# A change to a kernel

A Trainium2 kernel in raw Bass. Each change is traced through the code before it is run; then its result is given, and at the end why.

## The inputs

From the reference program:

~~~python
D_MODEL = 1024
BATCH = 1
SEQ = 256
DEPTH = 2
GRID_W = 64
CTX_LEN = 256
MLA_HEADS = 8
QK_NOPE = 64
QK_ROPE = 32
V_DIM = 64
Q_LORA = 256
KV_LORA = 128
Q_BLOCK = 128
ROPE_BASE = 10000.0
ATTN_SCALE = (QK_NOPE + QK_ROPE) ** -0.5
ATTN_W = MLA_HEADS * V_DIM
POOL_WINDOWS = (2, 4, 8, 16)
POOL_GROUPS = 4
POOL_W = D_MODEL // 2
POOL_GC = POOL_W // POOL_GROUPS
IN_W = Q_LORA + KV_LORA + QK_ROPE + POOL_W
IN_SPLITS = (Q_LORA, Q_LORA + KV_LORA, Q_LORA + KV_LORA + QK_ROPE)
MIX_W = ATTN_W + POOL_W
FNET_GROUPS = 4
FNET_GC = D_MODEL // FNET_GROUPS
D_FF_DENSE = 2816
N_EXPERTS = 8
TOP_K = 2
D_FF_EXPERT = 3584
N_EVEN = (DEPTH + 1) // 2
N_ODD = DEPTH // 2
EPS = 1e-6
kernel_name = "hybrid_mla_pool_fnet_moe_prefix_dit"
_drawn_inputs = setup_inputs
def setup_inputs(seed: int = 0) -> dict:
    key = jax.random.key(seed)
    ks = iter(jax.random.split(key, 32))
    D = D_MODEL
    HQ = MLA_HEADS * (QK_NOPE + QK_ROPE)
    HKV = MLA_HEADS * (QK_NOPE + V_DIM)
    def nrm(shape, scale):
        return jax.random.normal(next(ks), shape, jnp.float32) * scale
    return {
        "x": nrm((BATCH, SEQ, D), 1.0),
        "c": nrm((BATCH, D), 1.0),
        "ctx": nrm((BATCH, CTX_LEN, D), 1.0),
        "c_ctx": nrm((D,), 1.0),
        "ada_w": nrm((DEPTH, D, 6 * D), 0.5 * D ** -0.5),
        "ada_b": nrm((DEPTH, 6 * D), 0.02),
        "norm_mix_g": 1.0 + nrm((DEPTH, D), 0.02),
        "norm_ffn_g": 1.0 + nrm((DEPTH, D), 0.02),
        "mix_in_w": nrm((N_EVEN, D, IN_W), D ** -0.5),
        "cq_norm_g": 1.0 + nrm((N_EVEN, Q_LORA), 0.02),
        "ckv_norm_g": 1.0 + nrm((N_EVEN, KV_LORA), 0.02),
        "w_uq": nrm((N_EVEN, Q_LORA, HQ), Q_LORA ** -0.5),
        "w_ukv": nrm((N_EVEN, KV_LORA, HKV), KV_LORA ** -0.5),
        "pool_w": nrm((N_EVEN, POOL_GROUPS, POOL_GC, POOL_GC), POOL_GC ** -0.5),
        "pool_scale": 1.0 + nrm((N_EVEN, POOL_W), 0.02),
        "mix_out_w": nrm((N_EVEN, MIX_W, D), MIX_W ** -0.5),
        "ffn_w1": nrm((N_EVEN, D, D_FF_DENSE), D ** -0.5),
        "ffn_w3": nrm((N_EVEN, D, D_FF_DENSE), D ** -0.5),
        "ffn_w2": nrm((N_EVEN, D_FF_DENSE, D), D_FF_DENSE ** -0.5),
        "fnet_out_w": nrm((N_ODD, D, D), D ** -0.5),
        "router_w": nrm((N_ODD, D, N_EXPERTS), D ** -0.5),
        "moe_w1": nrm((N_ODD, N_EXPERTS, D, D_FF_EXPERT), D ** -0.5),
        "moe_w3": nrm((N_ODD, N_EXPERTS, D, D_FF_EXPERT), D ** -0.5),
        "moe_w2": nrm((N_ODD, N_EXPERTS, D_FF_EXPERT, D), D_FF_EXPERT ** -0.5),
        "final_g": 1.0 + nrm((D,), 0.02),
    }
def setup_inputs(seed=0):
    import zlib
    import numpy as np
    out = dict(_drawn_inputs(seed))
    spreads = {}
    factors = {'ctx': 4.238,
     'norm_mix_g': 6.921,
     'norm_ffn_g': 4.216,
     'cq_norm_g': 8.0,
     'ckv_norm_g': 8.0,
     'pool_scale': 6.458,
     'final_g': 2.851}
    for name, (base, spread) in spreads.items():
        noise = np.random.default_rng([zlib.crc32(name.encode()), seed]).standard_normal(out[name].shape)
        drawn = base * np.exp(spread * noise) if base else spread * noise
        out[name] = __import__('jax').numpy.asarray(drawn.astype(out[name].dtype))
    for name, factor in factors.items():
        out[name] = (out[name] * factor).astype(out[name].dtype)
    return out
~~~

## The kernel

This version passes the check below. Parts that the changes do not touch are left out, as marked.

~~~python
import math
from contextlib import ExitStack
import numpy as np
import concourse.bass as bass
from concourse import mybir
F32 = mybir.dt.float32
F32R = mybir.dt.float32r
I32 = mybir.dt.int32
ALU = mybir.AluOpType
ACT = mybir.ActivationFunctionType
AX_X = mybir.AxisListType.X
P = 128
D = 1024
KD = D // P
T = 256
TC = 256
TA = T + TC
GRID_W = 64
HEADS, NOPE, ROPE, VD = 8, 64, 32, 64
QK = NOPE + ROPE
Q_LORA, KV_LORA = 256, 128
WINDOWS = (2, 4, 8, 16)
NG = 4
GC = D // NG
HALF_GC = GC // 2 + 1
F_DENSE, F_EXPERT, EXPERTS = 2816, 3584, 8
# ... lines 27 to 30 left out
SCALE = float(QK) ** -0.5
EPS = 1e-6
CAP = 96
QUAD = 32
TRIPLES = CAP // QUAD
GROUP = 4
MAX_ROUNDS = -(-T // CAP)
# ... lines 38 to 40 left out
PIECE = 2048
RING = 14 * PIECE
FOURS = 4
STEPS = 12
# ... lines 45 to 48 left out
SPLITS_DENSE = 2
MIXER_BUFFERS = {"mixin": 3, "mixout": 4, "fnet": 3}
PRODUCTS = ((0, 0), (0, 1), (1, 0))
PAD = 8
PADDED = T + 2 * PAD
# ... lines 54 to 57 left out
    VEC[_name] = (_at, _at + _n)
    _at += _n
VECS = _at
# ... lines 61 to 67 stand in the diff
def dense_pieces():
    order = []
    for g in range(GROUPS):
        order += [("w1", g), ("w3", g)] + ([("w2", g - 1)] if g else [])
    return order + [("w2", GROUPS - 1)]
def expert_pieces():
    order = []
    for pair in range(3):
# ... lines 76 to 97 left out
def constants():
    con = np.zeros((P, CONS), np.float32)
    def put(name, a):
        con[:a.shape[0], CON[name][0]:CON[name][1]] = a
    put("ident", np.eye(P))
    put("mean", np.full((P, P), 1.0 / D))
    put("before", np.triu(np.ones((P, P)), 1))
    rot = np.zeros((QK, QK))
    half = ROPE // 4
    for b in (NOPE, NOPE + ROPE // 2):
        for j in range(half):
            rot[b + half + j, b + j] = -1.0
            rot[b + j, b + half + j] = 1.0
    put("rot", rot)
# ... lines 112 to 117 stand in the diff
    for e in range(EXPERTS):
        fold[e::QUAD, e] = 1.0
    put("fold", fold)
# ... lines 121 to 129 left out
    edge = np.ones((NG, 2, PAD))
    for g, w in enumerate(WINDOWS):
        count = np.clip(t - w // 2 + w, 0, T) - np.clip(t - w // 2, 0, T)
        edge[g] = w / np.stack([count[:PAD], count[-PAD:]])
    put("edge", np.tile(edge.reshape(1, -1), (P, 1)))
    c = np.arange(GC)
    a = 2.0 * np.pi * ((c[:, None] * c[None, :]) % GC) / GC
    half = np.concatenate([np.cos(a)[:, 0:HALF_GC], np.sin(a)[:, 0:HALF_GC]], axis=1)
# ... lines 138 to 145 left out
def build(nc, vec_d, con_d, rope_d, x_d, ctx_d, ada_d, mixa_d, mixb_d, attn_d, mixout_d, ffn_d,
          dft_d, fnet_d, router_d, moe_d, out_d):
    ctx = ExitStack()
    with ctx:
        def sb(name, cols, dt=F32):
            return ctx.enter_context(nc.sbuf_tensor(name, [P, cols], dt))
        def sem(name):
            return ctx.enter_context(nc.semaphore(name))
# ... lines 154 to 156 left out
        tail = nc.alloc_sbuf_tensor_at("tail", [P, 2816], F32, offset=ring_at + 4 * (RING + 11520))
# ... lines 158 to 161 left out
        ada = sb("ada", 2 * 96)
        moda = sb("moda", 5 * KD)
        rstd = sb("rstd", TA)
# ... lines 165 to 173 left out
        bank = [ctx.enter_context(nc.psum_tensor(f"bank{b}", [P, 512], F32)) for b in range(8)]
        def view(t, at, *dims):
            n = int(np.prod(dims))
            v = t[:, at:at + n]
            if len(dims) == 2:
                return v.rearrange("p (a b) -> p a b", a=dims[0])
            if len(dims) == 3:
                return v.rearrange("p (a b c) -> p a b c", a=dims[0], b=dims[1])
            return v
        def C(name):
            return con[:, CON[name][0]:CON[name][1]]
# ... lines 185 to 208 left out
        square_l = view(ring, scratch, KD, T)
# ... lines 210 to 214 left out
        w_ukv = view(work, 1536, 2, HEADS * VD)
        rope = view(work, 2560, 2, T)
# ... lines 217 to 223 stand in the diff
        logits_e = moe[:, 0:T]
        hiddenT = [view(moe, (n + 1) * TRIPLES * 2 * P, TRIPLES, 2 * P) for n in range(2)]
        assert TABLE == 32 and NG * PADDED == 1088
        slot_gate = small[:, 26:28]
        token_root = small[:, 240:242]
# ... lines 229 to 241 left out
        y_parts = [view(split, 4 * PIECE + n * D, D) for n in range(2)]
        spread = view(split, 4 * PIECE + 2 * D, 2, T)
        pick_group = view(split, 4 * PIECE + 2 * D + 2 * T, 2, GROUP * CAP)
        h_tok = [view(split, 2 * PIECE + n * 2 * D, 2, D) for n in range(2)]
        def plain(ap):
            return ap.bitcast(F32)
# ... lines 248 to 259 left out
        squared, mean_ready, root_ready = sem("squared"), sem("mean_ready"), sem("root_ready")
# ... lines 261 to 277 left out
        proj_ready, residual = sem("proj_ready"), sem("residual")
# ... lines 279 to 284 left out
        four_ready, four_high, four_low = sem("four_ready"), sem("four_high"), sem("four_low")
        logits_ready, logits_taken, logits_turned = sem("logits_ready"), sem("logits_taken"), sem("logits_turned")
# ... lines 287 to 297 stand in the diff
        sum_ready, sum_taken = sem("sum_ready"), sem("sum_taken")
        dve_step, pool_step = sem("dve_step"), sem("pool_step")
        out_ready, stored = sem("out_ready"), sem("stored")
        units, first_unit = [], {}
        def add(name, src, cols):
# ... lines 303 to 373 left out
        RUN_OF = {(part, u): n for n, (part, us, _, _) in enumerate(RUNS) for u in us}
        PREP = [("kr", 0)] + [("q", p) for p in range(4)] + [(kind, p) for p in range(4) for kind in ("rot", "k")] \
            + [("v", p) for p in range(4)]
        PREP_BY = ["act" if kind in ("q", "k", "v") else "dve" for kind, _ in PREP]
        NPREP = 6
# ... lines 379 to 384 stand in the diff
        ADA_TAKES = {2: 1.5, 8: 2, 10: 2.5}
        block = ctx.enter_context(nc.Block())
        @block.sync
        def _(sp):
# ... lines 389 to 422 left out
            sp.dma_start(view(ring, scratch + 13376, NG * P), attn_d[:, 2560:]).then_inc(pool_in, 16)
# ... lines 424 to 473 left out
            def link(ins):
                n_step[0] += 1
                ins.then_inc(pool_step, 1)
                pool.wait_ge(pool_step, n_step[0])
# ... lines 478 to 501 left out
        def _(act):
# ... lines 503 to 516 left out
            def per_token(b):
                return bank[b][:, 0:2 * P].rearrange("p (a b) -> p a b", a=2)[:, :, 0]
            def root(stage, source, out):
                act.wait_ge(mean_ready, stage + 1)
                nc.scalar.activation(out, source, ACT.Sqrt, bias=C("eps")).then_inc(root_ready, 1)
# ... lines 522 to 563 left out
            nc.scalar.activation(rstd[:, 0:T], bank[0][:, 0:T], ACT.Sqrt, bias=C("eps"),
                                 scale=float(D) / Q_LORA).then_inc(lora_root, 1)
            nc.scalar.activation(lora_sq[:, 1, :], bank[1][:, :], ACT.Sqrt, bias=C("eps"),
                                 scale=float(D) / KV_LORA).then_inc(lora_root, 1)
            for n, (kind, p) in enumerate(PREP):
# ... lines 569 to 572 left out
                if kind == "q":
                    nc.scalar.activation(queries[0:QK, 2 * p:2 * p + 2, :],
                                         b[0:QK, :].rearrange("p (a b) -> p a b", a=2), ACT.Copy).then_inc(prep_act, 1)
                elif kind == "k":
                    nc.scalar.activation(keys[0:NOPE, 2 * p, :], b[0:NOPE, :], ACT.Copy)
                    nc.scalar.activation(keys[0:NOPE, 2 * p + 1, :], b[NOPE:P, :], ACT.Copy).then_inc(prep_act, 1)
                else:
                    if p == 0:
                        act.wait_ge(pooled, NG)
                    nc.scalar.activation(values[:, p, :], b[:, :], ACT.Copy).then_inc(prep_act, 1)
                if (kind, p) == ("q", 3):
                    act.wait_ge(kr_roped, 1)
                    for hd in range(HEADS):
                        nc.scalar.activation(keys[NOPE:QK, hd, :], krT[NOPE:QK, :], ACT.Copy).then_inc(kr_spread, 1)
            act.wait_ge(pooled, NG)
            def turn_probs(n):
# ... lines 589 to 592 left out
                nc.scalar.activation(probsT[hd % 4][:, :, q * P:(q + 1) * P],
                                     bank[3 + n % 2][:, :].rearrange("p (a b) -> p a b", a=4), ACT.Copy).then_inc(probsT_taken, 1)
            for n in range(len(ITEMS)):
# ... lines 596 to 600 left out
                nc.scalar.activation(probs[:, n % 4, :], bank[n % 3][:, :], ACT.Exp, bias=small[:, 32 + n:33 + n],
                                     scale=SCALE, accum_out=small[:, 48 + n:49 + n]).then_inc(exp_ready, 1)
# ... lines 603 to 605 left out
            for g in range(NG):
                act.wait_ge(pool_ready, g // 2 + 1)
                nc.scalar.activation(mixed[0][:, NG + g, :], bank[3 + g // 2][:, (g % 2) * T:(g % 2) * T + T], ACT.Copy,
                                     scale=V("pool_scale")[:, g:g + 1]).then_inc(pool_high, 1)
            mixer_highs("mixout", MIXER_BUFFERS["mixout"])
            unit_wait(act, first_unit["ffn0"])
            act.wait_ge(mixer_used, first_piece["mixout"] + 5)
            nc.scalar.activation(high_d[:, 0, :], piece_view(0), ACT.Copy).then_inc(high_ready, 1)
            def squares(need):
                for k in range(KD):
                    act.wait_ge(residual, need + k + 1)
                    nc.scalar.activation(square_l[:, k, :], x[:, k, :], ACT.Square).then_inc(squared, 1)
            nc.scalar.activation(small[:, 242:243], C("eps"), ACT.Sqrt)
            squares(0)
            root(1, per_token(6), token_root)
            act.wait_ge(token_ready, 1)
            nc.scalar.activation(small[:, 243:244], C("eps"), ACT.Silu)
# ... lines 623 to 626 left out
            for q in range(1, len(DENSE)):
# ... lines 628 to 631 left out
                nc.scalar.activation(high_d[:, q % SPLITS_DENSE, :], piece_view(q), ACT.Copy).then_inc(high_ready, 1)
                done = q - SPLITS_DENSE
# ... lines 634 to 639 left out
                if done >= 0 and DENSE[done][0] == "w3":
# ... lines 641 to 644 left out
                    nc.scalar.activation(hidden_parts[g % 2][:, 0], hidden_tmp, ACT.Copy).then_inc(hidden_high, 1)
# ... lines 646 to 652 left out
            nc.scalar.activation(rows_parts[0][:, :, :, T:T + 1], dft_rows[:, :, :, 0:1], ACT.Copy).then_inc(rows_high, 1)
            for f in range(8):
# ... lines 655 to 657 left out
                nc.scalar.activation(into[:, :, P:GC], halves[:, :, 1:HALF_GC][:, :, ::-1], ACT.Copy).then_inc(spec_high, 1)
            mixer_highs("fnet", 0, 2)
            for f in range(4):
                act.wait_ge(four_ready, f + 1)
                nc.scalar.activation(fourier[0][:, 2 * f:2 * f + 2, :],
                                     bank[ROW_BANKS[f]][:, :].rearrange("p (a b) -> p a b", a=2), ACT.Copy).then_inc(four_high, 1)
# ... lines 664 to 668 left out
            def take_tok(n):
                f = TOK_ORDER[n]
                act.wait_ge(tok_ready, n + 1)
                nc.scalar.activation(h_tok[0][:, f // 2, (f % 2) * 512:(f % 2) * 512 + 512], bank[TOK_BANKS[f]][:, :], ACT.Copy).then_inc(tok_taken, 1)
            act.wait_ge(logits_ready, 1)
            nc.scalar.activation(logits_e, bank[4][:, 0:T], ACT.Copy).then_inc(logits_taken, 1)
# ... lines 675 to 678 left out
            def take_gathered(group):
                for k in range(0, KD, 2):
                    act.wait_ge(gathered, KD * group + (k + 1))
                    nc.scalar.activation(x_group[:, k, :], bank[5 + k % 3][:, 0:GROUP * CAP], ACT.Copy).then_inc(x_first, 1)
# ... lines 683 to 690 stand in the diff
                for g in range(TRIPLES):
                    if not (first and phase == 0):
                        act.wait_ge(e_turned, PHASES * TRIPLES * i + TRIPLES * (phase - 1) + g + 1)
                    nc.scalar.activation(gate_e[:, g, 0:n], bank[g][:, 0:n], ACT.Silu).then_inc(e_gate, 1)
            def expert(i, first):
                gates(i, 0, first)
# ... lines 697 to 705 stand in the diff
            for j in range(GROUP):
                expert(j, j == 0)
            act.wait_ge(loops_ready, 1)
            groups = act.value_load(loops[0:1, 0:1], min_val=EXPERTS // GROUP, max_val=EXPERTS // GROUP * MAX_ROUNDS)
            with nc.Fori(1, groups, engines=bass.OrderedEngineSet([act.engine]), hint_back_edge=True) as group:
# ... lines 711 to 720 stand in the diff
            def link(ins):
                n_step[0] += 1
                ins.then_inc(dve_step, 1)
                dve.wait_ge(dve_step, n_step[0])
            def rest(source, parts):
                return nc.vector.tensor_tensor(parts[1], source, plain(parts[0]), ALU.subtract)
            def mixer_lows(name, lo=0, hi=None):
                for m in range(first_piece[name] + lo, first_piece[name] + (len(MIXER[name]) if hi is None else hi)):
                    dve.wait_ge(mixer_high, m + 1)
                    nc.vector.tensor_tensor(mixer_part(m, 1), mixer_source(m), plain(mixer_part(m, 0)),
                                            ALU.subtract).then_inc(mixer_low, 1)
                    u = mixer_pieces[m][0]
                    if m + 1 == len(mixer_pieces) or mixer_pieces[m + 1][0] != u:
                        dve.wait_ge(mixer_low, m + 1)
                        dve.sem_inc(unit_free[unit_slot(u)], 1)
            def modulation(slot, name, lo, layer, part, who=0):
                at = 96 * layer + 2 * KD * part + who
                scale = ada[:, at:at + 2 * KD - who].rearrange("p (a b) -> p a b", b=2)[:, :, 0] if who == 0 else \
# ... lines 739 to 747 left out
            def take_ada(run):
# ... lines 749 to 752 left out
                for who in range(2):
                    out = ada[:, at:at + n].rearrange("p (a b) -> p a b", b=2)[:, :, who]
                    ins = nc.vector.tensor_tensor(out, turned[:, :, who], V("ada_b")[:, at // 2:(at + n) // 2], ALU.add)
                ins.then_inc(ada_taken, 1)
                dve.wait_ge(ada_taken, run + 1)
            def reciprocal(stage):
                dve.wait_ge(root_ready, stage + 1)
                nc.vector.reciprocal(token_root, token_root).then_inc(token_ready, 1)
                dve.wait_ge(rstd_spread, stage)
            def scale(source, target, slot, b):
# ... lines 763 to 770 left out
            def add_half(h):
# ... lines 772 to 775 left out
                total = ada_sum[:, u % 2, :]
                for k in range(4):
                    weight = cond[:, 4 * (h % 2) + k, 0:1]
                    if h % 2 == 0 and k == 0:
                        ins = nc.vector.tensor_scalar(total, half_view(h)[:, k, :], weight, None, ALU.mult)
                    else:
                        ins = nc.vector.scalar_tensor_tensor(out=total, in0=half_view(h)[:, k, :], scalar=weight, in1=total,
# ... lines 783 to 872 left out
            for n, (kind, p) in enumerate(PREP):
# ... lines 874 to 877 left out
                if kind == "kr":
                    ins = roped(lambda c: krT[NOPE:QK, 0:T], b, rope_tmp, 1)
# ... lines 880 to 999 left out
            nc.vector.tensor_scalar(mask_all, mask, float(D), None, ALU.mult).then_inc(mask_ready, 1)
            nc.vector.tensor_tensor(cols(64, 2), top2[:, :, 0], top1[:, :, 0], ALU.subtract).then_inc(gap_ready, 1)
# ... lines 1002 to 1011 left out
            def gates():
# ... lines 1013 to 1023 left out
                for r in range(1, MAX_ROUNDS):
                    link(nc.vector.tensor_scalar(cols(200 + r, 1), full, CAP * r + 0.5, None, ALU.is_gt))
                link(nc.vector.tensor_reduce(cols(210, 1), more, AX_X, ALU.add))
                link(nc.vector.tensor_scalar(cols(211, 1), cols(210, 1), float(EXPERTS // GROUP), float(EXPERTS // GROUP),
                                             ALU.mult, ALU.add))
                link(nc.vector.tensor_scalar(cols(212, 1), cols(210, 1), 1.0, None, ALU.add))
                link(nc.vector.tensor_scalar(cols(213, 1), cols(210, 1), float(STEPS * EXPERTS), float(STEPS * EXPERTS - FOURS),
# ... lines 1031 to 1042 stand in the diff
                    ins = nc.vector.tensor_tensor(pick_group[:, t, :].rearrange("p (a b) -> p a b", a=GROUP),
                                                  C("slot_of")[:, P:P + CAP].unsqueeze(1).to_broadcast(spots),
                                                  rank_at[:, t, bass.ds(GROUP * group, GROUP)].unsqueeze(2).to_broadcast(spots),
                                                  ALU.is_equal)
                ins.then_inc(group_picked, 1)
            def token_low(n):
                f = TOK_ORDER[n]
                dve.wait_ge(tok_taken, n + 1)
                half = slice((f % 2) * 512, (f % 2) * 512 + 512)
                nc.vector.tensor_tensor(h_tok[1][:, f // 2, half], bank[TOK_BANKS[f]][:, :], plain(h_tok[0][:, f // 2, half]),
                                        ALU.subtract).then_inc(tok_low, 1)
            def take_gathered(group):
                for k in range(1, KD, 2):
                    dve.wait_ge(gathered, KD * group + (k + 1))
                    nc.vector.tensor_copy(x_group[:, k, :], bank[5 + k % 3][:, 0:GROUP * CAP]).then_inc(x_second, 1)
            def take_y(done):
# ... lines 1059 to 1077 stand in the diff
                for g in range(TRIPLES):
                    dve.wait_ge(e_gate, before + (g + 1))
                    nc.vector.tensor_tensor(gate_e[:, g, 0:n], gate_e[:, g, 0:n], bank[g][:, n:2 * n],
                                            ALU.mult).then_inc(e_hidden, 1)
                for g in range(TRIPLES):
                    dve.wait_ge(e_hidden, before + (g + 1))
                    nc.vector.transpose(hiddenT[phase % 2][:, g, 0:n], gate_e[:, g, 0:n]).then_inc(e_turned, 1)
            def expert(i, first):
                hidden(i, 0)
                if not first:
# ... lines 1088 to 1100 stand in the diff
            group_picks(0)
# ... lines 1102 to 1109 stand in the diff
            group_picks(1)
            with nc.Fori(1, groups, engines=bass.OrderedEngineSet([dve.engine]), hint_back_edge=True) as group:
                take_gathered(group)
                for j in range(GROUP):
# ... lines 1114 to 1128 stand in the diff
            def unit(n, cols):
                s = unit_slot(n)
                return view(ring, s * UNIT, KD, cols)
            def ada_unit(part, u):
                n, run = first_unit[f"ada{part}_{u}"], RUN_OF[part, u]
# ... lines 1134 to 1143 left out
                pe.sem_inc(unit_free[unit_slot(n)], 1)
                if u == RUNS[run][1][-1]:
                    pe.sem_inc(rows_ready, 1)
# ... lines 1147 to 1152 left out
                    last = nc.tensor.transpose(bank[RUNS[run][3]][:, n * P:(n + 1) * P], rows[:, n * P:(n + 1) * P], C("ident"))
# ... lines 1154 to 1157 left out
            def sum_up(u):
# ... lines 1159 to 1162 left out
                for j in range(4):
                    last = mm(bank[SUM_BANKS[r]][:, 4 * n + j:4 * n + j + 1], ada_sum[:, u % 2, j * P:(j + 1) * P],
                              C("mean")[:, 0:1], start=True, stop=True)
                last.then_inc(sum_taken, 1)
                if n == 3:
                    pe.wait_ge(sum_taken, u + 1)
                    pe.sem_inc(ada_ready, 1)
            def mean(stage, before, source, b, lo=0, hi=KD):
                for k in range(lo, hi):
                    pe.wait_ge(squared, before + k + 1)
                    for t in range(2):
                        last = mm(bank[b][:, t * P:(t + 1) * P], source[:, k, t * P:(t + 1) * P], C("mean"),
                                  start=(k == 0 and t == 0), stop=(k == KD - 1), skip_group_check=True)
                if hi == KD:
                    last.then_inc(mean_ready, 1)
            def spread_root(stage, b):
                pe.wait_ge(token_ready, stage)
                for t in range(2):
                    last = mm(bank[b][:, T + t * P:T + (t + 1) * P], token_root[:, t:t + 1].to_broadcast([P, P]), C("ident"),
                              start=(t == 0), stop=(t == 1), skip_group_check=True)
                last.then_inc(rstd_spread, 1)
            def project(name, source, banks, stage, before, b):
# ... lines 1185 to 1211 left out
            pe.wait_ge(squared, 1)
# ... lines 1213 to 1216 left out
            pe.wait_ge(squared, 2)
# ... lines 1218 to 1339 left out
            for q, (kind, g) in enumerate(DENSE):
                high, low = high_d[:, q % SPLITS_DENSE, :], low_d[:, q % SPLITS_DENSE, :]
# ... lines 1342 to 1363 left out
                for n, (w, right) in enumerate(parts):
# ... lines 1365 to 1374 left out
                    else:
                        w = w.rearrange("p (a b) -> p a b", a=KD)
                        for j in range(2):
                            for k in range(KD):
                                if q == 0 and n != 1 and j == 0:
                                    pe.wait_ge(h_low if right else h_high, k + 1)
                                last = mm(bank[kind == "w3"][:, j * T:(j + 1) * T],
                                          w[:, k, j * P:(j + 1) * P], h_parts[:, right, k, :],
                                          start=(n == 0 and j == 0 and k == 0), stop=(n == 2 and k == KD - 1),
                                          skip_group_check=True)
# ... lines 1385 to 1430 left out
                            last = nc.tensor.transpose(bank[TOK_BANKS[2 * t]][:, k * P:(k + 1) * P], h[:, k, t * P:(t + 1) * P], C("ident"))
# ... lines 1432 to 1439 left out
                    last = nc.tensor.transpose(bank[TOK_BANKS[2 * t + 1]][:, j * P:(j + 1) * P], h[:, 4 + j, t * P:(t + 1) * P], C("ident"))
# ... lines 1441 to 1446 left out
            pe.sem_inc(scratch_free, 1)
# ... lines 1448 to 1451 left out
            mm(bank[5][:, 8:16], C("mean"), all0, start=False, stop=True).then_inc(rank_ready, 1)
            mm(bank[4][:, 0:8], C("mean"), all0, start=True, stop=False)
            mm(bank[4][:, 0:8], C("mean"), all1, start=False, stop=True).then_inc(counts_ready, 1)
            def gather(group):
                pe.wait_ge(group_picked, group + 1)
                for k in range(KD):
                    if k >= 3:
                        taken = x_first if k % 2 else x_second
                        pe.wait_ge(taken, KD // 2 * group + ((k - 3) // 2 + 1))
                    for n in range(2):
                        if isinstance(group, int) and k % 4 == 0:
                            pe.wait_ge(tok_low if n else tok_taken, k // 2 + 2)
                        for t in range(2):
                            last = mm(bank[5 + k % 3][:, 0:GROUP * CAP], h_tok[n][:, t, k * P:(k + 1) * P], pick_group[:, t, :],
# ... lines 1466 to 1477 stand in the diff
                step = STEP_OF["up", phase, half] + (first and phase == 0)
                count = 2 if phase == 3 else 4
                for at in range(count):
                    landed_wait(i, step, at)
                source = landed_all(step, count).rearrange("p s (k a c r) -> p s k a c r", k=4, a=4, c=4)
                for k in range(4):
                    for g in range(TRIPLES):
                        if half == 0 and k == 0 and not (first and phase == 0):
# ... lines 1486 to 1490 left out
                last.then_inc(e_used, 1)
            def down(phase, turned, i, step):
                pe.wait_ge(e_turned, turned)
                for at in range(2 if phase == 3 else 4):
                    landed_wait(i, step, at)
                    source = landed(step, at).rearrange("p (j n) -> p j n", j=2)
                    for m, (j, n, g, c, opens) in enumerate(DOWN):
                        blk = 2 * at + j
                        last = mm(bank[3 + n][c * QUAD:(c + 1) * QUAD, :],
                                  hiddenT[phase % 2][:, g, blk * QUAD:(blk + 1) * QUAD],
                                  source[:, j, n * 512:(n + 1) * 512],
                                  start=(phase == 0 and at == 0 and opens),
# ... lines 1503 to 1517 stand in the diff
                    pe.wait_ge(x_second, KD // 2 * group + 2)
                up(i, j, 0, 0, first)
                if j == 0:
                    pe.wait_ge(x_first, KD // 2 * (group + 1))
                    pe.wait_ge(x_second, KD // 2 * (group + 1))
# ... lines 1523 to 1526 left out
                if not first:
                    pe.wait_ge(spread_taken, i)
                    pe.wait_ge(part_added[3], i)
# ... lines 1530 to 1532 left out
                if not first:
                    pe.wait_ge(part_added[0], i)
                    combine(i, 3)
                    pe.wait_ge(y_low[1], i)
                down(0, PHASES * TRIPLES * i + 3, i, STEP_OF["down", 0])
                if not first:
                    pe.wait_ge(part_added[1], i)
                    pe.wait_ge(part_added[2], i)
# ... lines 1541 to 1549 left out
            for j in range(GROUP):
                expert(j, j, j == 0, 0)
            pe.wait_ge(loops_ready, 1)
            groups = pe.value_load(loops[0:1, 0:1], min_val=EXPERTS // GROUP, max_val=EXPERTS // GROUP * MAX_ROUNDS)
            with nc.Fori(1, groups, engines=bass.OrderedEngineSet([pe.engine]), hint_back_edge=True) as group:
                pe.wait_ge(part_added[3], GROUP * group)
                pe.wait_ge(spread_taken, GROUP * group)
                gather(group)
# ... lines 1558 to 1573 stand in the diff
    a = {k: np.asarray(v) for k, v in inputs.items()}
    def chunks(v):
        return v.reshape(-1, P).T
    def rows(w, cols):
        return w.reshape(KD, P, -1, cols).transpose(2, 1, 0, 3).reshape(-1, P, KD * cols)
    def dense(w1, w3, w2):
        of = {"w1": rows(w1, PAIR), "w3": rows(w3, PAIR),
              "w2": w2.reshape(GROUPS, 2, P, D).transpose(0, 2, 1, 3).reshape(GROUPS, P, PIECE)}
# ... lines 1582 to 1623 left out
~~~

## The check

Each version is built for the chip and then run in the instruction-level simulator with its race detector on. The run must end, and the outputs must be finite and agree with the reference within bounds. A version can fail by a data race, a semaphore race, a deadlock, NaN or inf, wrong values, a read of memory that it has not written, or a refusal by the build. The simulator fills memory that was never written with NaN and refuses most reads of bytes that still belong to an earlier tile.

## Change 1, to the kernel above

~~~diff
--- before.py
+++ after.py
@@ -61,7 +61,7 @@
 CON = {}
 _at = 0
 for _name, _n in (("ident", P), ("mean", P), ("before", P), ("rot", QK), ("iota8", EXPERTS),
-                  ("slot_of", 2 * P), ("edge", NG * 2 * PAD), ("first_slot", MAX_ROUNDS + 1), ("eps", 1), ("fold", EXPERTS)):
+                  ("slot_of", 2 * P), ("edge", NG * 2 * PAD), ("first_slot", MAX_ROUNDS + 1), ("slot_row", 2), ("eps", 1), ("fold", EXPERTS)):
     CON[_name] = (_at, _at + _n)
     _at += _n
 CONS = _at
@@ -112,6 +112,7 @@
     put("iota8", np.tile(np.arange(EXPERTS), (P, 1)))
     slots = np.concatenate([QUAD * g + np.arange(QUAD) for rows in Y_ROWS for g in rows])
     put("slot_of", np.tile(slots, (P, 1)))
+    put("slot_row", slots.reshape(2, P).T / D)
     put("first_slot", np.tile(1.0 + CAP * np.arange(MAX_ROUNDS + 1), (P, 1)))
     put("eps", np.full((P, 1), EPS))
     fold = np.zeros((P, EXPERTS))
@@ -217,7 +218,9 @@
         router = view(work, 3456, KD, EXPERTS)
         ada_sum = view(work, 0, 2, 512)
         x_group = view(work, 0, KD, GROUP * CAP)
-        pick = view(tail, 0, 2, 2, P)
+        turn_rank, turn_gate = view(tail, 0, 2, P), view(tail, 2 * P, 2, P)
+        moe_sum = view(tail, 4 * P, 2, D)
+        gate_junk = view(rstd, 0, 2, T)
         rank_at = view(work, 3328, 2, TABLE)
         gate_at = view(work, 3392, 2, TABLE)
         gate_e = view(moe, 0, TRIPLES, 2 * P)
@@ -287,11 +290,13 @@
         tok_ready, tok_taken, counts_ready = sem("tok_ready"), sem("tok_taken"), sem("counts_ready")
         gap_ready, odds_ready, mask_ready, rank_ready, loops_ready = (
             sem("gap_ready"), sem("odds_ready"), sem("mask_ready"), sem("rank_ready"), sem("loops_ready"))
-        pick_ready, gathered, x_first, x_second = sem("pick_ready"), sem("gathered"), sem("x_first"), sem("x_second")
+        turn_ready, gathered, x_first, x_second = sem("pick_ready"), sem("gathered"), sem("x_first"), sem("x_second")
         group_picked, tok_low = sem("group_picked"), sem("tok_low")
         e_used, e_gate, e_hidden, e_turned = sem("e_used"), sem("e_gate"), sem("e_hidden"), sem("e_turned")
         y_high, y_low = ([sem(f"{name}{n}") for n in range(2)] for name in ("y_high", "y_low"))
-        spread_turned, spread_taken = sem("spread_turned"), sem("spread_taken")
+        rank_spread, spread_taken = sem("rank_spread"), sem("spread_taken")
+        gate_turned, gate_spread, slot_gates = sem("gate_turned"), sem("gate_spread"), sem("slot_gates")
+        last_high, last_low, last_ready = sem("last_high"), sem("last_low"), sem("last_ready")
         part_ready, part_added = ([sem(f"{name}{pair}") for pair in range(4)] for name in ("part_ready", "part_added"))
         ada_done = sem("ada_done")
         half_in, half_free = [sem(f"half_in{n}") for n in range(2)], [sem(f"half_free{n}") for n in range(2)]
@@ -379,6 +384,7 @@
         def prep_taken(eng, n):
             s = prep_act if PREP_BY[n] == "act" else prep_dve
             eng.wait_ge(s, sum(b == PREP_BY[n] for b in PREP_BY[:n + 1]))
+        LAST_BANKS = (5, 7, 0, 1)
         TOK_ORDER, TOK_BANKS = (0, 2, 1, 3), (1, 3, 2, 0)
         ITEMS = [(hd, q) for hd in range(HEADS) for q in range(2)]
         ADA_ITEMS = {n: (2, (n - 1) // 2) for n in range(1, 8, 2)}
@@ -683,8 +689,7 @@
             def take_y(i, step):
                 act.wait_ge(e_used, STEPS * i + step)
                 for n in range(2):
-                    nc.scalar.activation(y_parts[0][:, n * 512:(n + 1) * 512], bank[3 + n][:, :], ACT.Copy,
-                                         scale=slot_gate[:, n:n + 1]).then_inc(y_high[n], 1)
+                    nc.scalar.activation(y_parts[0][:, n * 512:(n + 1) * 512], bank[3 + n][:, :], ACT.Copy).then_inc(y_high[n], 1)
             def gates(i, phase, first):
                 n = P if phase == 3 else 2 * P
                 act.wait_ge(e_used, STEPS * i + STEP_OF["up", phase, 1] + (first and phase == 0))
@@ -697,9 +702,6 @@
                 if not first:
                     take_y(i, STEP_LAST)
                 gates(i, 1, first)
-                act.wait_ge(spread_turned, i + 1)
-                nc.scalar.activation(slot_gate, bank[6][:, 510:512], ACT.Copy)
-                nc.scalar.activation(spread, bank[7][:, :].rearrange("p (a b) -> p a b", a=2), ACT.Copy).then_inc(spread_taken, 1)
                 gates(i, 2, first)
                 gates(i, 3, first)
             take_gathered(0)
@@ -711,10 +713,15 @@
                 take_gathered(group)
                 for j in range(GROUP):
                     expert(GROUP * group + j, False)
-            take_y(GROUP * groups, 0)
+            act.wait_ge(e_used, STEPS * GROUP * groups)
+            act.wait_ge(slot_gates, 1)
+            for pair in range(4):
+                n, at = pair // 2, 2 * P * pair
+                nc.scalar.activation(y_parts[0][:, at:at + 2 * P], bank[3 + n][:, 2 * P * (pair % 2):2 * P * (pair % 2 + 1)], ACT.Copy,
+                                     scale=slot_gate[:, n:n + 1]).then_inc(last_high, 1)
             nc.scalar.activation(small[:, 242:243], C("eps"), ACT.Sqrt)
             squares(3 * KD)
-            root(4, per_token(0), token_root)
+            root(4, per_token(6), token_root)
         @block.vector
         def _(dve):
             n_step = [0]
@@ -1031,12 +1038,15 @@
                                              ALU.mult, ALU.add))
                 link(nc.vector.tensor_copy(loops[:, :], cols(211, 3)))
                 nc.vector.memset(small[:, 31:32], 0.0).then_inc(loops_ready, 1)
-            def picks(i):
+            def turn_ranks(i):
+                for t in range(2):
+                    ins = nc.vector.tensor_scalar(turn_rank[:, t, :], C("ident"), rank_at[:, t, bass.ds(i, 1)], None, ALU.mult)
+                ins.then_inc(turn_ready, 1)
+            def take_spread(i):
+                dve.wait_ge(rank_spread, i + 1)
                 for n in range(2):
-                    for t in range(2):
-                        ins = nc.vector.tensor_scalar(pick[:, n, t, :], C("slot_of")[:, n * P:(n + 1) * P],
-                                                      rank_at[:, t, bass.ds(i, 1)], None, ALU.is_equal)
-                ins.then_inc(pick_ready, 1)
+                    ins = nc.vector.tensor_scalar(spread[:, n, :], bank[7][:, 0:T], C("slot_row")[:, n:n + 1], None, ALU.is_equal)
+                ins.then_inc(spread_taken, 1)
             def group_picks(group):
                 spots = [P, GROUP, CAP]
                 for t in range(2):
@@ -1059,19 +1069,13 @@
                 for n in range(2):
                     dve.wait_ge(y_high[n], done)
                     half = slice(n * 512, (n + 1) * 512)
-                    nc.vector.scalar_tensor_tensor(out=y_parts[1][:, half], in0=bank[3 + n][:, :], scalar=slot_gate[:, n:n + 1],
-                                                   in1=plain(y_parts[0][:, half]), op0=ALU.mult,
-                                                   op1=ALU.subtract).then_inc(y_low[n], 1)
-            def add_part(pair, last_turn=False):
-                for k in (2 * pair, 2 * pair + 1):
-                    at = 96 + 2 * (KD * 5 + k)
-                    ins = nc.vector.scalar_tensor_tensor(out=x[:, k, :], in0=bank[5 + pair % 3][:, (k % 2) * T:(k % 2) * T + T],
-                                                   scalar=ada[:, at:at + 1], in1=x[:, k, :],
-                                                   op0=ALU.mult, op1=ALU.add)
-                    if last_turn:
-                        ins.then_inc(residual, 1)
-                if not last_turn:
-                    ins.then_inc(part_added[pair], 1)
+                    nc.vector.tensor_tensor(y_parts[1][:, half], bank[3 + n][:, :], plain(y_parts[0][:, half]),
+                                            ALU.subtract).then_inc(y_low[n], 1)
+            def add_part(pair, i):
+                n, t = pair // 2, pair % 2
+                total = moe_sum[:, t, n * 512:(n + 1) * 512]
+                nc.vector.scalar_tensor_tensor(out=total, in0=bank[5 + pair % 3][:, :], scalar=gate_at[:, t, bass.ds(i, 1)],
+                                               in1=total, op0=ALU.mult, op1=ALU.add).then_inc(part_added[pair], 1)
             def hidden(i, phase):
                 n = P if phase == 3 else 2 * P
                 before = PHASES * TRIPLES * i + TRIPLES * phase
@@ -1088,13 +1092,13 @@
                     take_y(i)
                     for pair in range(3):
                         dve.wait_ge(part_ready[pair], i)
-                        add_part(pair)
+                        add_part(pair, i - 1)
                 hidden(i, 1)
                 if not first:
                     dve.wait_ge(part_ready[3], i)
-                    add_part(3)
-                dve.wait_ge(spread_turned, i + 1)
-                picks(i + 1)
+                    add_part(3, i - 1)
+                take_spread(i)
+                turn_ranks(i + 1)
                 hidden(i, 2)
                 hidden(i, 3)
             dve.sem_inc(part_added[3], 1)
@@ -1102,8 +1106,9 @@
             for n in range(4):
                 token_low(n)
             take_gathered(0)
-            picks(0)
+            turn_ranks(0)
             gates()
+            link(nc.vector.memset(moe_sum, 0.0))
             for j in range(GROUP):
                 expert(j, j == 0)
             groups = dve.value_load(loops[0:1, 0:1], min_val=EXPERTS // GROUP, max_val=EXPERTS // GROUP * MAX_ROUNDS)
@@ -1114,15 +1119,38 @@
                     expert(GROUP * group + j, False)
                 group_picks(group + 1)
             turns = GROUP * groups
-            take_y(turns)
+            for t in range(2):
+                ins = nc.vector.tensor_scalar(turn_gate[:, t, :], C("ident"), gate_at[:, t, bass.ds(turns - 1, 1)], None, ALU.mult)
+            ins.then_inc(gate_turned, 1)
+            dve.wait_ge(gate_spread, 1)
+            for n in range(2):
+                ins = nc.vector.scalar_tensor_tensor(out=gate_junk[:, n, :], in0=plain(spread[:, n, :]), scalar=float(D),
+                                                     in1=bank[6][:, 0:T], op0=ALU.mult, op1=ALU.mult,
+                                                     accum_out=slot_gate[:, n:n + 1])
+            link(ins)
+            dve.sem_inc(slot_gates, 1)
+            def last_rest(pair):
+                n, at = pair // 2, 2 * P * pair
+                dve.wait_ge(last_high, pair + 1)
+                nc.vector.scalar_tensor_tensor(out=y_parts[1][:, at:at + 2 * P], in0=bank[3 + n][:, 2 * P * (pair % 2):2 * P * (pair % 2 + 1)],
+                                               scalar=slot_gate[:, n:n + 1], in1=plain(y_parts[0][:, at:at + 2 * P]),
+                                               op0=ALU.mult, op1=ALU.subtract).then_inc(last_low, 1)
+            last_rest(0)
+            last_rest(1)
             for pair in range(4):
-                dve.wait_ge(part_ready[pair], turns)
-                add_part(pair, last_turn=True)
+                dve.wait_ge(last_ready, pair + 1)
+                for k in (2 * pair, 2 * pair + 1):
+                    at = 96 + 2 * (KD * 5 + k)
+                    nc.vector.scalar_tensor_tensor(out=x[:, k, :], in0=bank[LAST_BANKS[pair]][:, (k % 2) * T:(k % 2) * T + T],
+                                                   scalar=ada[:, at:at + 1], in1=x[:, k, :],
+                                                   op0=ALU.mult, op1=ALU.add).then_inc(residual, 1)
+                if pair < 2:
+                    last_rest(pair + 2)
             reciprocal(4)
             o = view(ring, 0, KD, T)
             for k in range(KD):
                 nc.vector.scalar_tensor_tensor(out=o[:, k, :], in0=x[:, k, :], scalar=V("final_g")[:, k:k + 1],
-                                               in1=bank[0][:, T:2 * T], op0=ALU.mult, op1=ALU.mult).then_inc(out_ready, 1)
+                                               in1=bank[6][:, T:2 * T], op0=ALU.mult, op1=ALU.mult).then_inc(out_ready, 1)
         @block.tensor
         def _(pe):
             mm = nc.tensor.matmul
@@ -1466,12 +1494,19 @@
                                       start=(n == 0 and t == 0), stop=(n == 1 and t == 1))
                     last.then_inc(gathered, 1)
             def combine(done, pair):
-                pe.wait_ge(y_low[pair // 2], done)
+                n, t = pair // 2, pair % 2
+                pe.wait_ge(y_low[n], done)
+                for high in range(2):
+                    last = mm(bank[5 + pair % 3][:, :], spread[:, n, t * P:(t + 1) * P], y_parts[high][:, n * 512:(n + 1) * 512],
+                              start=(high == 0), stop=(high == 1))
+                last.then_inc(part_ready[pair], 1)
+            def combine_last(pair):
+                pe.wait_ge(last_low, pair + 1)
                 for k in (2 * pair, 2 * pair + 1):
-                    for n in range(2):
-                        last = mm(bank[5 + pair % 3][:, (k % 2) * T:(k % 2) * T + T],
-                                  y_parts[n][:, k * P:(k + 1) * P], spread[:, k // 4, :], start=(n == 0), stop=(n == 1))
-                last.then_inc(part_ready[pair], 1)
+                    for high in range(2):
+                        last = mm(bank[LAST_BANKS[pair]][:, (k % 2) * T:(k % 2) * T + T], y_parts[high][:, k * P:(k + 1) * P],
+                                  spread[:, k // 4, :], start=False, stop=(high == 1), skip_group_check=True)
+                last.then_inc(last_ready, 1)
             def landed_wait(i, step, at):
                 pe.wait_ge(piece_in[step % FOURS][at], 16 * loads_at(i, step, at))
             def up(i, j, phase, half, first):
@@ -1503,15 +1538,10 @@
                                   stop=(phase == 3 and at == 1 and m in DOWN_ENDS), skip_group_check=True)
                 last.then_inc(e_used, 1)
             def spreads(i):
-                pe.wait_ge(pick_ready, i + 1)
-                for n in range(2):
-                    for t in range(2):
-                        mm(bank[6][:, 510 + n:511 + n], pick[:, n, t, :], gate_at[:, t, bass.ds(i, 1)],
-                           start=(t == 0), stop=(t == 1))
-                for n in range(2):
-                    for t in range(2):
-                        last = nc.tensor.transpose(bank[7][:, n * T + t * P:n * T + (t + 1) * P], pick[:, n, t, :], C("ident"))
-                last.then_inc(spread_turned, 1)
+                pe.wait_ge(turn_ready, i + 1)
+                for t in range(2):
+                    last = mm(bank[7][:, t * P:(t + 1) * P], C("mean"), turn_rank[:, t, :], start=True, stop=True)
+                last.then_inc(rank_spread, 1)
             def expert(i, j, first, group):
                 if j == 0:
                     pe.wait_ge(x_first, KD // 2 * group + 2)
@@ -1558,16 +1588,24 @@
                 for j in range(GROUP):
                     expert(GROUP * group + j, j, False, group)
             turns = GROUP * groups
+            pe.wait_ge(part_added[1], turns - 1)
+            pe.wait_ge(gate_turned, 1)
+            for t in range(2):
+                last = mm(bank[6][:, t * P:(t + 1) * P], C("mean"), turn_gate[:, t, :], start=True, stop=True)
+            last.then_inc(gate_spread, 1)
             down(3, PHASES * TRIPLES * turns, turns, 0)
             pe.wait_ge(part_added[3], turns)
             pe.wait_ge(spread_taken, turns)
-            for pair in range(3):
-                combine(turns, pair)
-            mean(4, 2 + 3 * KD, square_l, 0, 0, 2)
-            pe.wait_ge(residual, 3 * KD + 2)
-            combine(turns, 3)
-            mean(4, 2 + 3 * KD, square_l, 0, 2)
-            spread_root(4, 0)
+            for k in range(KD):
+                for t in range(2):
+                    mm(bank[LAST_BANKS[k // 2]][:, (k % 2) * T + t * P:(k % 2) * T + (t + 1) * P], moe_sum[:, t, k * P:(k + 1) * P],
+                       C("ident"), start=(k % 2 == 0 and t == 0), stop=False, skip_group_check=True)
+            for pair in range(4):
+                combine_last(pair)
+                if pair >= 2:
+                    mean(4, 2 + 3 * KD, square_l, 6, 2 * (pair - 2), 2 * (pair - 1))
+            mean(4, 2 + 3 * KD, square_l, 6, 4)
+            spread_root(4, 6)
 def kernel(**inputs):
     import concourse.bacc as _bacc
     from concourse.bass_utils import run_bass_kernel_spmd as _run
~~~

### Trace

1. Hunks in order.
 - `CON` gains `slot_row` (2 columns, 8 bytes); it is filled with `slots.reshape(2, P).T / D`.
 - `pick` (tail 0:512) becomes `turn_rank` 0:256, `turn_gate` 256:512 and `moe_sum` 512:2560. `gate_junk` lies on `rstd`.
 - Semaphores: `turn_ready` keeps the name "pick_ready", `rank_spread` replaces `spread_turned`, and six are new. `LAST_BANKS = (5, 7, 0, 1)` is added.
 - ACT: `take_y` loses its scale, the two spread copies go, and a new tail has four half-bank copies. The last root reads bank 6.
 - DVE: `turn_ranks`, `take_spread`, an unscaled `take_y`, `add_part` into `moe_sum`, a memset, and a new tail.
 - PE: `combine` is token-major, `combine_last` is new, `spreads` writes bank 7 only, and there is a new tail.

2. Sizes. `moe_sum` ends at 512 + 2048 = 2560, and `tail` has 2816 columns. `gate_junk` needs 512 and `rstd` has TA = 512. `split` uses 8192 + 2048 + 512 + 768 = 11520 columns up to `pick_group`, matching the tail offset `RING + 11520`. Other tenants of tail 512:2560 stand on omitted lines. The memset comes after four `token_low` calls, each waiting `tok_taken`, and after `gates()`, so the token transposes have finished.

3. Does the new spread hold the right bits? `mm(bank[7][:, t*P..], C("mean"), turn_rank)` multiplies a diagonal of ranks by 1/1024, giving every partition rank/1024. `slot_row` holds slots/1024. Both are exact power-of-two scalings, so `is_equal` is exact. The result is [slot, token] for each n, as the transposed pick was. `rank_at` reaches column `turns`, at most 24 of 32, as `picks(i + 1)` did.

4. Reuse of `spread` and `turn_rank`. DVE writes spread i after `part_ready[3] >= i`, the last combine of turn i-1. `turn_ranks(i + 1)` follows `rank_spread >= i + 1`, so PE has read turn i's diagonal. PE waits `spread_taken >= i` in expert i before combining; one increment per turn remains, now from DVE. The same wait protects bank 7 from pair 2 and, with `GROUP * group`, from the next gather. The line calling `spreads(i)` is left out; the printed waits on `part_added[1]` and `[2]` are beside that region.

5. Token-major combine. lhsT is `spread[:, n, t*P..]`, rhs is a 512-wide half of y, and the output is 128 tokens by 512 columns in one bank. Pairs 0 to 3 are (n,t) = (0,0), (0,1), (1,0), (1,1), and `add_part` indexes the same way with `gate_at[:, t, i-1]`. Pairs 0 and 1 still read half 0, so the y write-after-read waits keep their meaning. The memset is linked before the first add, and between adds of one pair stand `part_added`, PE and `part_ready`.

6. Counts at the end. `part_added[3]` starts with `sem_inc` 1 and gains one in each expert 1..turns-1, reaching `turns`. `part_added[1]` reaches turns-1. With turns = 8 the waits are 8 and 7, both reached. `y_high` and `y_low` reach turns-1, and no remaining wait asks for more. `e_used` reaches 12 × turns with the last `down`.

7. Tail cycle check. DVE posts `gate_turned` after its last expert; PE writes bank 6, free because pair 1 was added, and posts `gate_spread`; DVE computes `slot_gate`, links it, then posts `slot_gates`; ACT needs that and `e_used`. After `last_rest(0)` and `last_rest(1)`, PE does last_ready 1 and 2; DVE gives residuals and last_low 3, then 4. PE's pair 2 needs last_low 3, which needs only last_ready 1 and last_high 3. `mean(..., 0, 2)` needs two squares from residuals already given. The chain runs out without a cycle.

8. Is the slot gate right? Bank 6 holds gate/1024 per token; spread × 1024 × bank 6 summed over tokens gives the gate of each slot. `accum_out` on `scalar_tensor_tensor` is new for that call in the printed text. The Trainium skill states that a Vector op can write out its accumulator as a second instruction, but does not name this builder's sum rule.

9. PSUM of the last sum. Banks 0 and 1 are free: `down(3)` waited for all `e_turned`, which follow the last `e_hidden` and `e_gate`. Bank 5 is free by `part_added[3]`, bank 7 by `spread_taken` and pair 2's add. In each bank `start` is set only on the first 128 columns; the others find clear bits and overwrite, and `combine_last` with `start=False` then adds on set bits. The Trainium skill's PSUM page gives this overwrite-or-add rule. `moe_sum` as lhsT with the identity gives [dim, token], matching `y_parts` by `spread`.

10. `y_parts[0]` in the tail. ACT waits for every `e_used`, so all earlier combines have issued and finished in matmul order. The four pieces `at = 256 * pair` cover 1024 columns and read banks 3, 3, 4, 4.

11. Do ACT and DVE meet in one bank? ACT signals `last_high` 1 and goes on to columns 256:512 of bank 3, while `last_rest(0)` reads columns 0:256 of bank 3. Nothing orders those two reads. The PSUM page says two engines reading one bank and quadrant collide on the chip. Both are reads of disjoint columns, so no data dependency is broken. The printed passing ACT code also splits banks 3 and 4 into halves with `pool_high` per half, but its DVE partner is left out and settles nothing. Whether the simulator's detector counts two reads remains open.

12. Final norm. `mean` with b = 6 starts after DVE's reads of bank 6, through `residual` and `squared`. `per_token(6)` reads columns 0 and 128, `spread_root(4, 6)` writes 256:512, and the output reads those columns. All three indices moved together.

13. Weighing. Values, counts and reuse hold on the printed lines. The riskiest access is the pair of unordered reads in bank 3 (and again bank 4), which closes only if read against read is allowed; next come the accumulator output and the six extra semaphores. The likelier forecast is a pass, with a bank conflict as the main alternative.

Verdict before the run: it passes the check (chance of passing: 66 in 100).

### Result

The version failed with a data race.

~~~text
PsumBankConflict: PSUM bank conflict (core 0): DVE READ(bank3) and the earlier Activation READ(bank3) both use PSUM bank 3, partitions 0-31, and nothing orders them: the earlier instruction is Activation instruction #368 and engine DVE is only synchronized with Activation instructions through #367.
Prior Instruction I-1859 : ACT Activation out=[dt.float32r@split_50_set+8448:[[14336, 128], [1, 256]]] in=[dt.float32@bank3_set+256:[[512, 128], [1, 256]], 0, dt.float32@small_set+26:[[244, 128], [1, 1]], 0] func=ActivationFunctionType.Copy  update:S[last_high]++1
Current Instruction I-3704 : DVE TensorScalarPtr wait:S[last_high]>=1 out=[dt.float32r@split_50_set+9216:[[14336, 128], [1, 256]]] in=[dt.float32@bank3_set:[[512, 128], [1, 256]], dt.float32@small_set+26:[[244, 128], [1, 1]], dt.float32@split_50_set+8192:[[14336, 128], [1, 256]]] op0=AluOpType.mult reverse0=False op1=AluOpType.subtract reverse1=False apply_transpose=False is_tensor_scalar_addr=False is_scalar_tensor_tensor=True is_tensor_tensor_scan=False negate_second_output=False  update:S[last_low]++1
~~~

## Why change 1 failed

Another version passed the same check. Against the failing version (the hunks that bear on the fault; 5 others are left out):

~~~diff
--- before.py
+++ after.py
@@ -384,7 +384,8 @@
         def prep_taken(eng, n):
             s = prep_act if PREP_BY[n] == "act" else prep_dve
             eng.wait_ge(s, sum(b == PREP_BY[n] for b in PREP_BY[:n + 1]))
-        LAST_BANKS = (5, 7, 0, 1)
+        LAST_BANKS, LAST_PAIRS = (5, 7, 0, 1), (0, 2, 1, 3)
+        LAST_CHUNKS = tuple(2 * pair + n for pair in LAST_PAIRS for n in range(2))
         TOK_ORDER, TOK_BANKS = (0, 2, 1, 3), (1, 3, 2, 0)
         ITEMS = [(hd, q) for hd in range(HEADS) for q in range(2)]
         ADA_ITEMS = {n: (2, (n - 1) // 2) for n in range(1, 8, 2)}
@@ -715,12 +716,14 @@
                     expert(GROUP * group + j, False)
             act.wait_ge(e_used, STEPS * GROUP * groups)
             act.wait_ge(slot_gates, 1)
-            for pair in range(4):
+            for done, pair in enumerate(LAST_PAIRS):
                 n, at = pair // 2, 2 * P * pair
+                if done >= 2:
+                    act.wait_ge(last_low, done - 1)
                 nc.scalar.activation(y_parts[0][:, at:at + 2 * P], bank[3 + n][:, 2 * P * (pair % 2):2 * P * (pair % 2 + 1)], ACT.Copy,
                                      scale=slot_gate[:, n:n + 1]).then_inc(last_high, 1)
             nc.scalar.activation(small[:, 242:243], C("eps"), ACT.Sqrt)
-            squares(3 * KD)
+            squares(3 * KD, LAST_CHUNKS)
             root(4, per_token(6), token_root)
         @block.vector
         def _(dve):
@@ -1129,23 +1132,24 @@
                                                      accum_out=slot_gate[:, n:n + 1])
             link(ins)
             dve.sem_inc(slot_gates, 1)
-            def last_rest(pair):
+            def last_rest(done):
+                pair = LAST_PAIRS[done]
                 n, at = pair // 2, 2 * P * pair
-                dve.wait_ge(last_high, pair + 1)
+                dve.wait_ge(last_high, done + 1)
                 nc.vector.scalar_tensor_tensor(out=y_parts[1][:, at:at + 2 * P], in0=bank[3 + n][:, 2 * P * (pair % 2):2 * P * (pair % 2 + 1)],
                                                scalar=slot_gate[:, n:n + 1], in1=plain(y_parts[0][:, at:at + 2 * P]),
                                                op0=ALU.mult, op1=ALU.subtract).then_inc(last_low, 1)
             last_rest(0)
             last_rest(1)
-            for pair in range(4):
-                dve.wait_ge(last_ready, pair + 1)
+            for done, pair in enumerate(LAST_PAIRS):
+                dve.wait_ge(last_ready, done + 1)
                 for k in (2 * pair, 2 * pair + 1):
                     at = 96 + 2 * (KD * 5 + k)
                     nc.vector.scalar_tensor_tensor(out=x[:, k, :], in0=bank[LAST_BANKS[pair]][:, (k % 2) * T:(k % 2) * T + T],
                                                    scalar=ada[:, at:at + 1], in1=x[:, k, :],
                                                    op0=ALU.mult, op1=ALU.add).then_inc(residual, 1)
-                if pair < 2:
-                    last_rest(pair + 2)
+                if done < 2:
+                    last_rest(done + 2)
             reciprocal(4)
             o = view(ring, 0, KD, T)
             for k in range(KD):
@@ -1500,8 +1505,9 @@
                     last = mm(bank[5 + pair % 3][:, :], spread[:, n, t * P:(t + 1) * P], y_parts[high][:, n * 512:(n + 1) * 512],
                               start=(high == 0), stop=(high == 1))
                 last.then_inc(part_ready[pair], 1)
-            def combine_last(pair):
-                pe.wait_ge(last_low, pair + 1)
+            def combine_last(done):
+                pair = LAST_PAIRS[done]
+                pe.wait_ge(last_low, done + 1)
                 for k in (2 * pair, 2 * pair + 1):
                     for high in range(2):
                         last = mm(bank[LAST_BANKS[pair]][:, (k % 2) * T:(k % 2) * T + T], y_parts[high][:, k * P:(k + 1) * P],
~~~

The ACT tail runs `for pair in range(4)`. Pairs 0 and 1 both have `n = pair // 2` equal to 0, so both copies read `bank[3 + n]`, bank 3, and each only increments `last_high`. DVE's `last_rest(0)` waits for `last_high` 1 and then reads bank 3, while ACT may already be on pair 1's read. No wait orders them.

The message names this pair. The ACT instruction writes from 8448, which is 8192 + 256 (pair 1). The DVE instruction writes from 9216, which is 8192 + 1024 (`y_parts[1]`, pair 0). DVE is synchronized only through #367, and pair 1's copy is #368. Pairs 2 and 3 have the same gap in bank 4.

The repair takes pairs in order `(0, 2, 1, 3)`, so neighbouring turns alternate banks. From the third turn, ACT executes `act.wait_ge(last_low, done - 1)`, so it returns to a bank only after DVE's earlier read of it. `last_rest` and `combine_last` count by turn in that order. This cures the overlap.

The rule comes from the message and from the Trainium skill's PSUM page, which measured a ScalarE read against a VectorE read of one bank and quadrant, disjoint columns included. It raised `PSUM_COLLISION`, and colliding reads mostly returned wrong data. A chip would be exposed to harm whenever the reads overlap in time (not run).

The trace in hindsight. Step 11 found the exact pair: ACT's columns 256:512 of bank 3 against `last_rest(0)` on columns 0:256, with "Nothing orders those two reads." It then excused them because "Both are reads of disjoint columns, so no data dependency is broken" and left the detector's view open. Step 13 turned that open point into a pass.

The assumption was that a bank conflict needs a data dependency. Step 11 cites the PSUM page for a collision, and that page's measurement includes ACT and DVE reads of disjoint columns. The run reports its `PsumBankConflict` as a data race, and the message names two reads. So an unordered pair on one bank already was the failure.

The printed loop code offered a contrast. In `take_y`, ACT reads one whole bank per `y_high[n]` and DVE waits for that same n, so ACT's next read falls in the other bank. The tail split each bank in two and lost that. The counts and sizes in the other steps hold against the printed lines.

To carry over. When a change splits a PSUM bank's evacuation into pieces that ScalarE and VectorE both read, check that each ScalarE read and each VectorE read of that bank are ordered one way or the other, since two unordered reads of disjoint columns still conflict per bank and quadrant.
